# A change to a kernel

A Trainium2 kernel in raw Bass. Each change is traced through the code before it is run; then its result is given, and at the end why.

## The inputs

From the reference program:

~~~python
D_MODEL = 1024
BATCH = 1
SEQ = 512
DEPTH = 2
N_MEM = 256
N_MIXERS = 2
N_A = (DEPTH + 1) // 2
N_B = DEPTH // 2
MIX_WIDTH = D_MODEL
MEM_HEADS = 4
MEM_HEAD_DIM = MIX_WIDTH // 4 // MEM_HEADS
MEM_WIDTH = MEM_HEADS * MEM_HEAD_DIM
MIXER_WIDTH = MIX_WIDTH - MEM_WIDTH
GLA_HEADS = 4
GLA_DV = MIXER_WIDTH // GLA_HEADS
GLA_DK = GLA_DV // 2
GLA_HK = GLA_HEADS * GLA_DK
GLA_GATE_RANK = 16
GLA_GATE_TAU = 16.0
GLA_CHUNK = 64
GLA_IN = 2 * GLA_HK + MIXER_WIDTH + GLA_GATE_RANK + MEM_WIDTH + MIX_WIDTH
DIL_GROUPS = ((128, 1), (512, 4), (2048, 16))
DIL_HEADS = 6
DIL_HEAD_DIM = MIXER_WIDTH // DIL_HEADS
DIL_IN = len(DIL_GROUPS) * 3 * MIXER_WIDTH + MEM_WIDTH + MIX_WIDTH
ROPE_THETA = 500000.0
ROPE_DIM = DIL_HEAD_DIM // 4
NORM_EPS = 1e-6
GRID_W = 64
CTX_LEN = 256
HEAD_DIM = 64
ROPE_THETA_2 = 10000.0
Q_BLOCK = 128
RMS_EPS = 1e-6
H_A = 8
NOPE_A = 64
ROPE_A = 32
V_A = 64
Q_LORA = 384
KV_LORA = 256
H_B = 8
KV_B = 2
G_B = H_B // KV_B
H_C = 16
WIN_R = 8
WIN_C = 16
def setup_inputs(seed=0):
    out = dict(first_inputs(seed))
    for name, value in second_inputs(seed + 1).items():
        if name != "x":
            out[name + "_2"] = value
    return out
def setup_inputs(seed=0):
    import zlib
    import numpy as np
    out = dict(_drawn_inputs(seed))
    spreads = {}
    factors = {'mem_norm_w': 8.0,
     'gla_norm_w': 3.603,
     'norm_mix_2': 3.303,
     'mla_q_norm_2': 8.0,
     'mla_kv_norm_2': 3.005,
     'gqa_q_norm_2': 8.0,
     'gqa_k_norm_2': 7.578,
     'na_rpb_2': 6.588,
     'moe_b_rg_2': 5.02,
     'moe_b_re_2': 5.18}
    for name, (base, spread) in spreads.items():
        noise = np.random.default_rng([zlib.crc32(name.encode()), seed]).standard_normal(out[name].shape)
        drawn = base * np.exp(spread * noise) if base else spread * noise
        out[name] = __import__('jax').numpy.asarray(drawn.astype(out[name].dtype))
    for name, factor in factors.items():
        out[name] = (out[name] * factor).astype(out[name].dtype)
    return out
~~~

## The kernel

This version passes the check below. Parts that the changes do not touch are left out, as marked.

~~~python
from contextlib import ExitStack
import numpy as np
import concourse.bass as bass
from concourse import mybir
F32 = mybir.dt.float32
U32 = mybir.dt.uint32
ALU = mybir.AluOpType
ACT = mybir.ActivationFunctionType
AX = mybir.AxisListType.X
P = 128
D = 1024
KT = D // P
# ... lines 13 to 27 left out
class Marks:
    def __init__(self, counter, stage):
        self.counter, self.stage, self.sem, self.count = counter, stage, counter.sem, 0
    def up(self, key=None):
        s = self.counter
        s.count += 1
        self.count = s.count
        if key is not None:
            assert (self.stage, key) not in s.marks, (self.stage, s.name, key)
            s.marks[self.stage, key] = s.count
        return s.sem, s.unit
    def at(self, key):
        s = self.counter
        return s.sem, (1 if s.board.plan is None else s.board.plan[s.name][self.stage, key]) * s.unit
# ... lines 42 to 47 left out
    def sig(self, full, unit=1):
        if full not in self.views:
            stage, _, name = full.rpartition(".")
            if name not in self.counters:
                self.counters[name] = Signal(self, name, unit)
            assert self.counters[name].unit == unit, full
            self.views[full] = Marks(self.counters[name], stage)
        return self.views[full]
# ... lines 56 to 59 left out
def shape_constants():
# ... lines 61 to 63 left out
    c["ident"] = np.eye(P, dtype=np.float32)
# ... lines 65 to 74 left out
    half = 16
    inv = np.float32(500000.0) ** (-np.arange(half, dtype=np.float32) / np.float32(half))
# ... lines 77 to 90 left out
    cb, sb = axial(64)
# ... lines 92 to 115 left out
def build(nc, A, out, plan):
    ctx = ExitStack()
    with ctx:
        board = Board(nc, ctx, plan)
        sig, dma = board.sig, board.dma
        T, S, V, G, Q = nc.tensor, nc.scalar, nc.vector, nc.gpsimd, nc.sync
        named = {}
        def sb(stack, name, shape, dt=F32):
            named[name] = named.get(name, -1) + 1
            name = f"{name}_{named[name]}" if named[name] else name
            return stack.enter_context(nc.sbuf_tensor(name, shape, dt))
# ... lines 127 to 131 left out
        ident = sb(ctx, "ident", [P, P])
# ... lines 133 to 135 left out
        hrow = [hrows[:, n, :] for n in range(2)]
        eps_c = sb(ctx, "eps_c", [P, 1])
        cv = sb(ctx, "cv", [P, KT, 2])
        mods = nc.dram_tensor("mods", [2, 2, 6 * D], F32, kind="Internal").ap()
# ... lines 140 to 156 left out
        def mm_acc(out_ap, pairs):
            n = len(pairs)
            for j, (a, b) in enumerate(pairs):
# ... lines 160 to 170 left out
        def setup():
# ... lines 172 to 176 left out
            Q.dma_start(ident[:], A["c_ident"]).then_inc(*const_in.up("ident"))
# ... lines 178 to 191 left out
        class FirstNorm:
# ... lines 193 to 230 left out
            def tensor(self):
                for j in range(len(self.tiles)):
                    T.wait_ge(*f_rows.at((self.name, j)))
                    for g in range(2):
                        if j >= 2:
                            T.wait_ge(*(f_copied_s if g else f_copied_v).at((self.name, j - 2)))
                        for k in range(4):
                            ins = T.transpose(PS[:, self.banks[j % 2][g], k * P:(k + 1) * P],
                                              self.rows[j][:, (4 * g + k) * P:(4 * g + k + 1) * P], ident[:])
                        ins.then_inc(*f_turned.up((self.name, j, g)))
        lat_norm = FirstNorm("x", [X[:, CT + n, :] for n in range(LT)], gn0, [hrow[n % 2] for n in range(LT)], hT,
# ... lines 242 to 245 left out
        class Attention:
# ... lines 247 to 261 left out
            def groups(self, u):
                nb = u["n"] // P
                by_v = (lambda i: i == 1 and nb < 7) if self.v_copies is None else self.v_copies
                return [(i, g0, min(4, nb - g0), by_v(i)) for i, g0 in enumerate(range(0, nb, 4))]
# ... lines 266 to 273 left out
            def dve_score(self, u, x):
                src, w, st = self.src(u, x), self.Pr[x % self.n_p], self.stat[x % 4]
                V.wait_ge(*self.scores.at((self.name, x)))
                if u["bias"]:
# ... lines 278 to 280 left out
                    for k, (o, a, m) in enumerate(parts):
# ... lines 282 to 299 left out
            def pe_turn(self, u, x):
# ... lines 301 to 303 left out
                for i, g0, m, by_v in gs:
# ... lines 305 to 308 left out
                    for j in range(m):
                        ins = T.transpose(PS[:, self.pt_banks[i], j * P:(j + 1) * P],
                                          w[:, (g0 + j) * P:(g0 + j + 1) * P], ident[:])
# ... lines 312 to 344 left out
        def spread(first, last, steps):
            return [(first + k * (last - first + 1) // len(steps), f) for k, f in enumerate(steps)]
        def unit_order(items, per_item, steps, turn_first):
            total = items * per_item
            order = [[f for _, f in steps(0)]]
            later = [(at + (j - 1) * per_item, f) for j in range(1, items) for at, f in steps(j)]
            for x in range(-3, total):
                here = [("score", x + 3)] if x + 3 < total else []
                if 0 <= x + 1 < total:
                    here.append(("turn", x + 1))
# ... lines 355 to 358 left out
                order.append(here + [f for at, f in later if at == x])
            return order
# ... lines 361 to 370 left out
        def load_mem_w(layer, w_in, q_off, i):
            wkv = A["w_memkv"][layer]
            for j, (w, c) in enumerate(((w_in, q_off + P * i), (wkv, P * i), (wkv, P * i + 256))):
                Q.dma_start(mem_w(i)[j][:, :, 0, :], w_cols(w, c, P)).then_inc(
                    *w_mem_got[i].up(layer if j == 2 else None))
        def memory_attention(layer, more_loads):
            name = f"memory{layer}"
            UNITS = 2 * LT
            with ExitStack() as st:
# ... lines 380 to 394 left out
                order = [("project", 0), ("score", 0), ("score", 1), ("project", 1)]
                for x in range(UNITS):
                    order.append(("turn", x))
                    if x + 2 < UNITS:
                        order.append(("score", x + 2))
                    if x:
                        order.append(("values", x - 1))
                order.append(("values", UNITS - 1))
                def tensor():
                    for what, x in order:
# ... lines 405 to 419 left out
                        elif what == "score":
# ... lines 421 to 430 left out
                        elif what == "turn":
# ... lines 432 to 434 left out
                            for j in range(4):
                                ins = T.transpose(PS[:, T_BANK, j * P:(j + 1) * P],
                                                  Pr[x % 3][:, j // 2, j % 2 * P:(j % 2 + 1) * P], ident[:])
# ... lines 438 to 447 left out
                def scalar():
                    for what, x in order:
# ... lines 450 to 452 left out
                        elif what == "score":
# ... lines 454 to 461 left out
                        elif what == "turn":
# ... lines 463 to 466 left out
                def vector():
                    for what, x in order:
# ... lines 469 to 473 left out
                        elif what == "score":
# ... lines 475 to 482 left out
                        elif what == "turn":
# ... lines 484 to 505 left out
        def gate_project_norm(name, w_out, wg, tiles, last=None):
            nt = LT
            with ExitStack() as st:
# ... lines 509 to 523 left out
                def sync():
# ... lines 525 to 529 left out
                    else:
                        Q.dma_start(gains[0][:], bcast(A["final_norm_w"], D)).then_inc(*gains_in.up())
                        Q.dma_start(gains[1][:], bcast(mods[0, 0, D:2 * D], D)).then_inc(*gains_in.up())
                        Q.dma_start(gains[2][:], bcast(mods[0, 0, 0:D], D)).then_inc(*gains_in.up())
# ... lines 534 to 536 left out
                        Q.dma_start(cg[1], bcast(mods[0, 1, D:2 * D], D)).then_inc(*gains_in.up())
                        Q.dma_start(cg[2], bcast(mods[0, 1, 0:D], D)).then_inc(*gains_in.up(name))
                def turn(i):
                    n = tiles[i]
                    T.wait_ge(*gated.at((name, nt + n)))
                    for g in range(2):
                        if i:
                            T.wait_ge(*(copied_s if g else copied_v).at((name, i - 1)))
                        for k in range(4):
                            ins = T.transpose(PS[:, g, k * P:(k + 1) * P],
                                              OT[:, CT + n, (4 * g + k) * P:(4 * g + k + 1) * P], ident[:])
                        ins.then_inc(*turned.up((name, i, g)))
                def turn_normed(i):
                    T.wait_ge(*normed.at((name, i)))
                    for g in range(2):
                        if i:
                            T.wait_ge(*(n_copied_s if g else n_copied_v).at((name, i - 1)))
                        for k in range(4):
                            ins = T.transpose(PS[:, 2 + g, k * P:(k + 1) * P],
                                              hrow[i % 2][:, (4 * g + k) * P:(4 * g + k + 1) * P], ident[:])
                        ins.then_inc(*n_turned.up((name, i, g)))
                def turn_context(t):
                    T.wait_ge(*normed.at((name, "ctx", t)))
                    for g in range(2):
                        T.wait_ge(*((n_copied_s if g else n_copied_v).at((name, "ctx", 0)) if t else
                                    (copied_s if g else copied_v).at((name, nt - 1))))
                        for k in range(4):
                            ins = T.transpose(PS[:, g, k * P:(k + 1) * P],
                                              c_rows[:, t, (4 * g + k) * P:(4 * g + k + 1) * P], ident[:])
# ... lines 566 to 569 left out
                def tensor():
                    for x, (c, n) in enumerate(gates):
# ... lines 572 to 577 left out
                    turn(0)
                    turn(1)
                    T.wait_ge(*wo_got.at(name))
                    for i, n in enumerate(tiles):
# ... lines 582 to 588 left out
                        if i + 2 < nt:
                            turn(i + 2)
# ... lines 591 to 596 left out
                def root(i, src, a, z, up, junk):
                    for j, rows_ in enumerate(src):
# ... lines 599 to 613 left out
                def scalar():
                    for x, (c, n) in enumerate(gates):
# ... lines 616 to 624 left out
                    for i, n in enumerate(tiles):
# ... lines 626 to 660 left out
                def vector():
                    for x, (c, n) in enumerate(gates):
# ... lines 663 to 675 left out
                    for i, n in enumerate(tiles):
# ... lines 677 to 689 left out
                        h = hrow[i % 2]
# ... lines 691 to 711 left out
                return dict(turn=turn_rest,
                            lat=[n_copied_v.at((name, nt - 2)), n_copied_s.at((name, nt - 2))],
                            all=[n_copied_v.at((name, nt - 1)), n_copied_s.at((name, nt - 1))],
                            bank=lambda b: added.at((name, b)), projected=out_mm.at((name, nt - 1, 1)),
                            copied=[n_copied_v.at((name, "ctx", 1)), n_copied_s.at((name, "ctx", 1))])
        w_a = A["w_in_a"][0]
        def gla():
            DK, DV, NCH, H = 96, 192, SEQ // 64, 4
            with ExitStack() as st:
# ... lines 721 to 741 left out
                v_got, u_got, l_got, decay = sig("gla.v_s"), sig("gla_u"), sig("gla_l"), sig("gla_decay")
# ... lines 743 to 777 left out
                def tensor():
                    T.wait_ge(*const_in.at("ident"))
# ... lines 780 to 787 left out
                    for h in range(H):
# ... lines 789 to 807 left out
                        for n in range(LT):
                            ins = T.transpose(PS[:, 6, n * DK:(n + 1) * DK], gko[:, n * P:(n + 1) * P],
                                              ident[0:DK, 0:DK])
# ... lines 811 to 816 left out
                        T.wait_ge(*v_got.at(h))
# ... lines 818 to 830 left out
                def scalar():
# ... lines 832 to 838 left out
                    for h in range(H):
# ... lines 840 to 851 left out
                        for j in range(2):
                            S.copy(vv[:, 2 * j:2 * j + 2, :],
                                   PS[:, 3 + j, 0:2 * DV].rearrange("p (a b) -> p a b", a=2)).then_inc(
                                *v_got.up(h if j else None))
# ... lines 856 to 933 left out
        with ExitStack() as sg_:
            wg = gate_weights(sg_)
            memory_attention(0, lambda: load_gates("out0", wg, w_a, 1808))
            gate_project_norm("out0", A["w_out"][0], wg, list(range(LT)))
        def dilated():
            H, AW = 6, 256
            BLK, NC = AW // P, 6 * D // AW
            with ExitStack() as st:
# ... lines 942 to 944 left out
                qk2 = [[sb(st, f"qk{m}{g}", [P, 2, SEQ]) for g in range(3)] for m in range(2)]
                qk = [[[qk2[m][g][:, j, :] for j in range(2)] for g in range(3)] for m in range(2)]
                vg = [[sb(st, f"vg{m}{g}", [P, LT, P]) for g in range(3)] for m in range(2)]
                rt = sb(st, "rt", [32, 2, SEQ])
                SHARED = (7, 5)
# ... lines 950 to 963 stand in the diff
                    q_k, v_g = qk[h % 2], vg[h % 2]
                    for n in range(LT):
                        lo = max(n - 1, 0)
                        ranges = [(0, lo, n + 1), (1, 0, n + 1), (2, 0, n + 1)]
                        mcol = [(2 - (n + 1 - lo)) * P, (2 + LT - n - 1) * P, (2 + 2 * LT - n - 1) * P]
                        blocks = [(g, b) for g, a, z in ranges for b in range(a, z)]
                        def scores(o, n=n, blocks=blocks, q_k=q_k):
                            return [(o[:, x * P:(x + 1) * P], q_k[g][0][:, n * P:(n + 1) * P],
                                     q_k[g][1][:, b * P:(b + 1) * P]) for x, (g, b) in enumerate(blocks)]
                        def bias(src, dst, ranges=ranges, mcol=mcol):
                            at_, parts = 0, []
                            for (g, a, z), mc in zip(ranges, mcol):
                                wd = (z - a) * P
                                parts.append((dst[:, at_:at_ + wd], src[:, at_:at_ + wd], mask[:, mc:mc + wd]))
                                at_ += wd
# ... lines 979 to 982 left out
                def steps(h):
                    first = []
                    for g in range(3):
                        first += [("qk", (h, g, 0)), ("qk", (h, g, 1)), ("rope", (h, g))]
                    return spread(-3, 0, first) + spread(0, 1, [("v", (h, g)) for g in range(3)])
                order = []
                for x, here in enumerate(unit_order(H, LT, steps, False)):
# ... lines 990 to 996 stand in the diff
                        if lengthy[k] and beside:
# ... lines 998 to 1011 stand in the diff
                    Q.dma_start(mask[:], A["c_dil_mask"]).then_inc(*const.up())
                    Q.dma_start(cosT[:], A["c_dil_cos"]).then_inc(*const.up())
                    Q.dma_start(sinT[:], A["c_dil_sin"]).then_inc(*const.up("all"))
                    Q.wait_ge(*zeroed.last())
                    for k in range(2):
                        load_ada(k, 0)
                    for what, a in order:
                        if what == "rope":
                            h, g = a
                            Q.wait_ge(*qk_got.at((h, g, 1)))
# ... lines 1022 to 1028 left out
                                Q.wait_ge(*v_mm.at((h, g)))
                            if h + 1 < H:
                                load_dil_w(h + 1, g)
                            elif g < 2:
                                load_mem_w(1, w_b, 6912, g)
                        elif what == "ada" and a + 1 < NC:
# ... lines 1035 to 1044 stand in the diff
                        what, a = f
                        if what == "qk":
                            h, g, j = a
                            T.wait_ge(*w_got[g].at((h, g)))
                            mm_acc(bank_of(f), [(wq[g][:, k, j, :], hT[:, k, 0:SEQ]) for k in range(KT)]).then_inc(
                                *qk_mm.up(a))
                        elif what == "v":
                            h, g = a
                            bank = bank_of(f)
                            for n in range(LT):
                                ins = mm_acc(bank[:, n * P:(n + 1) * P],
                                             [(hT[:, k, n * P:(n + 1) * P], wq[g][:, k, 2, :]) for k in range(KT)])
                            ins.then_inc(*v_mm.up(a))
                        elif what == "ada":
                            bank = bank_of(f)
                            if a == 0:
# ... lines 1061 to 1076 stand in the diff
                                    T.wait_ge(*roped.at((a // LT, g)))
                            at.pe_score(units[a], a)
                        elif what == "turn":
                            at.pe_turn(units[a], a)
                        elif what == "values":
                            if a % LT == 0:
                                T.wait_ge(*v_got.at((a // LT, 2)))
                            at.pe_values(units[a], a)
# ... lines 1085 to 1093 stand in the diff
                            S.wait_ge(*qk_mm.at(a))
                            if h >= 2:
                                S.wait_ge(*at.scores.at(("dilated", (h - 1) * LT - 1)))
                            S.copy(qk[h % 2][g][j], bank).then_inc(*qk_got.up(a))
                        elif what == "v":
                            h, g = a
                            S.wait_ge(*v_mm.at(a))
                            if h >= 2:
                                S.wait_ge(*at.valued.at(("dilated", (h - 1) * LT - 1)))
# ... lines 1103 to 1116 stand in the diff
                            at.act_turn(units[a], a)
                        elif what == "values":
                            at.act_values(units[a], a)
# ... lines 1120 to 1132 stand in the diff
                            V.wait_ge(*swapped.at(a))
                            V.tensor_tensor(rt[:], rt[:], sinT[:].unsqueeze(1).to_broadcast([32, 2, SEQ]),
                                            ALU.mult).then_inc(*rope_step.up())
                            V.tensor_tensor(x, x, cosT[:].unsqueeze(1).to_broadcast([32, 2, SEQ]),
                                            ALU.mult).then_inc(*rope_step.up())
                            V.wait_ge(*rope_step.last())
                            V.tensor_tensor(x, x, rt[:], ALU.add).then_inc(*roped.up(a))
                        elif what == "score":
                            at.dve_score(units[a], a)
                        elif what == "turn":
                            at.dve_turn(units[a], a)
                sync()
                Q.wait_ge(*row_out.last())
# ... lines 1146 to 1149 left out
        flat = mods.rearrange("k v (q n) -> (k v q) n", n=192)
        m_all, b_all = hrow[0][:, 0:192], hrow[1][:, 512:704]
        b_got, biased, mods_out = dma("ada_bias"), sig("mods.normed"), dma("mods.stored")
# ... lines 1153 to 1202 left out
        def mixer_ab():
            with ExitStack() as st:
# ... lines 1205 to 1228 left out
                with ExitStack() as sw:
# ... lines 1230 to 1244 left out
                    with nc.allow_non_contiguous_dma("norm weights as columns"):
# ... lines 1246 to 1249 left out
                        for half in range(2):
                            r = slice(64 * half, 64 * half + 64)
                            Q.dma_start(gains[r, 5:6], A["gqa_q_norm_2"][0].rearrange("(p a) -> p a", a=1)).then_inc(
                                *ab_in.up())
                            Q.dma_start(gains[r, 6:7], A["gqa_k_norm_2"][0].rearrange("(p a) -> p a", a=1)).then_inc(
                                *ab_in.up("all" if half else None))
# ... lines 1256 to 1275 left out
                    def bank(i):
                        return 4 + i % 4
                    def tensor():
                        def bank_free(i):
                            if i < 4:
                                T.wait_ge(*left["bank"](4 + i))
                            else:
                                T.wait_ge(*p_got.at(key_of[i - 4]))
                        def project(i):
# ... lines 1285 to 1287 left out
                            mm_acc(PS[r, bank(i), 0:z - a], [(wx[:, k, c0:c0 + m], hT[:, k, a:z])
                                                             for k in range(KT)]).then_inc(*p_mm.up((nm, s)))
                        def sums(s):
                            a, z = SPANS[s]
                            for g, (js, summer, width) in enumerate(groups):
# ... lines 1293 to 1299 left out
                        def value(i):
                            what, n = jobs_all[i]
                            bank_free(i)
                            if what == "vb":
                                mm_acc(PS[:, bank(i), 0:P], [(hT[:, k, n * P:(n + 1) * P], wx[:, k, 800:928])
                                                             for k in range(KT)]).then_inc(*p_mm.up(("vb", n)))
                            else:
                                T.wait_ge(*normed.at((1 if n >= 3 else 0, 1)))
                                mm_acc(PS[:, bank(i), :], [(ckv[k][:, n * P:(n + 1) * P], wv[:, k, :])
# ... lines 1309 to 1314 left out
                        left["turn"]()
# ... lines 1316 to 1336 left out
                    def scalar():
                        def copy(i):
                            S.wait_ge(*p_mm.at(key_of[i]))
                            what, f = jobs_all[i]
                            if what == "part":
                                (nm, dst, r, c0, m), s = f
                                a, z = SPANS[s]
                                out_, in_ = dst[r, a:z], PS[r, bank(i), 0:z - a]
                            elif what == "vb":
                                out_, in_ = vb[:, f, :], PS[:, bank(i), 0:P]
                            else:
                                out_, in_ = va[:, f, :], PS[:, bank(i), :]
                            S.copy(out_, in_).then_inc(*p_got.up(key_of[i]))
                        def squares(s):
                            a, z = SPANS[s]
                            S.wait_ge(*p_got.last())
                            for g, (js, _, _) in enumerate(groups):
# ... lines 1354 to 1358 left out
                        def rooted(s):
                            a, z = SPANS[s]
                            for g, (js, _, width) in enumerate(groups):
# ... lines 1362 to 1417 left out
                with ExitStack() as sh:
# ... lines 1419 to 1441 left out
                    def steps(p):
# ... lines 1443 to 1447 left out
                        return [[("gq", (p, 0))], [("gq", (p, 1))], both("sum", ()), [], both("grope", ()), []]
                    order = [f for part in steps(0) for f in part]
                    for x in range(UNITS):
                        p, n = divmod(x, NT)
                        order.append(("score", x))
                        if x:
                            order.append(("late", x - 1))
                        if p + 1 < PAIRS:
                            order += steps(p + 1)[n]
                        if n % 2 and x >= 3:
                            order.append(("values", (x - 3) // 2))
                        order.append(("turn", x))
                    order += [("late", UNITS - 1), ("values", UNITS // 2 - 1)]
                    shared = [f for f in order if f[0] in ("q", "k", "rope", "gq", "sum", "grope", "values")]
                    W_BANK = {f: 6 + i % 2 for i, f in enumerate(shared)}
                    before = dict(zip(shared[2:], shared))
                    read_out = {"q": q_got, "k": k_got, "rope": r_step, "gq": q_got, "sum": ln_got, "grope": r_step,
# ... lines 1465 to 1485 left out
                    def tensor():
                        last_copy = {}
                        for f in order:
# ... lines 1489 to 1516 left out
                            elif what == "sum":
# ... lines 1518 to 1525 left out
                            elif what == "score":
# ... lines 1527 to 1552 left out
                            elif what in ("turn", "late"):
                                for i, (bank, blocks, by_v) in enumerate(groups(a)):
# ... lines 1555 to 1557 left out
                                    if bank in last_copy:
                                        T.wait_ge(*(PT_v if by_v else PT_s).at(last_copy[bank]))
                                    last_copy[bank] = (a, i)
                                    for c, (hd, j) in enumerate(blocks):
                                        ins = T.transpose(PS[:, bank, c * P:(c + 1) * P], Pr[:, hd, j * P:(j + 1) * P],
                                                          ident[:])
                                    ins.then_inc(*turned.up((a, i)))
                            elif what == "values":
# ... lines 1566 to 1575 left out
                                for u in range(2):
                                    for hd in range(2):
                                        one = stat[(2 * a + u) % 4][:, 6 + hd:7 + hd]
                                        ins = T.matmul(W[64 * hd:64 * hd + 64, (2 + u) * P:(3 + u) * P],
                                                       one.to_broadcast([P, 64]), ident[:], start=True, stop=True)
                                ins.then_inc(*valued.up(a))
                    def turned_copied_s(x, i):
                        bank, blocks, by_v = groups(x)[i]
# ... lines 1584 to 1586 left out
                        S.copy(PT[x // 2 % 2][blocks[0][0]][:, 0:4, x % 2 * P:(x % 2 + 1) * P],
                               PS[:, bank, :].rearrange("p (b q) -> p b q", b=4)).then_inc(*PT_s.up((x, i)))
                    def scalar():
                        for f in order:
# ... lines 1591 to 1616 left out
                            elif what == "sum" and a[1] == 1:
                                p = a[0]
                                for s in range(2):
                                    S.wait_ge(*summed.at((p, s)))
                                    S.activation(sq[s][:], PS[:, W_BANK[("sum", (p, s))], 0:NSPAN], ACT.Ln, bias=eps_c[:],
# ... lines 1622 to 1625 left out
                            elif what == "score":
# ... lines 1627 to 1635 left out
                            elif what == "turn":
# ... lines 1637 to 1654 left out
                    def vector():
                        for f in order:
# ... lines 1657 to 1669 left out
                            elif what == "sum" and a[1] == 1:
# ... lines 1671 to 1683 left out
                            elif what == "score":
# ... lines 1685 to 1693 left out
                            elif what == "turn":
# ... lines 1695 to 1698 left out
                                bank, blocks, _ = groups(x)[i]
# ... lines 1700 to 1703 left out
                                for hd in range(2):
                                    V.tensor_copy(PT[x // 2 % 2][hd][:, j0:j0 + 2, x % 2 * P:(x % 2 + 1) * P],
                                                  PS[:, bank, 2 * hd * P:2 * (hd + 1) * P].rearrange("p (b q) -> p b q", b=2)
# ... lines 1707 to 1721 left out
        class bias_builder:
            def __init__(self, s, bias_t):
                self.half = NH * NR // 2
# ... lines 1725 to 1733 left out
            def sync(self):
                half = self.half
# ... lines 1736 to 1738 left out
                for j in range(2):
                    Q.dma_start(self.rp[0:half, j, 0:31], flat[j * half:(j + 1) * half, :]).then_inc(*self.b_in.up())
# ... lines 1741 to 1745 left out
            def tensor(self, a, z):
                half = self.half
                if a == 0:
                    T.wait_ge(*self.b_in.at("all"))
                    for j in range(2):
                        ins = T.transpose(PS[0:32, 4, j * half:(j + 1) * half], self.rp[0:half, j, :],
                                          ident[0:half, 0:half])
# ... lines 1753 to 1759 left out
            def scalar(self, a, z):
                if a < 0:
                    S.wait_ge(*self.b_mm.at("rT"))
                    S.copy(self.rT[0:32, :], PS[0:32, 4, 0:2 * self.half]).then_inc(*self.r_got.up("rT"))
# ... lines 1764 to 1778 left out
        def neighbours(bias_t, spare):
            E = NH // 2
            with ExitStack() as st:
# ... lines 1782 to 1795 left out
                q_got, k_got, v_got = sig("na.q_s"), sig("na.k_v"), sig("na.v_s")
# ... lines 1797 to 1808 left out
                order = [("q", 0), ("k", (0, 0)), ("k", (0, 1))]
                for x in range(UNITS):
                    order += [("score", x)] + ([("late", x - 1)] if x else []) + pieces(x) + [("turn", x)]
                order += [("late", UNITS - 1), ("values", UNITS // 2 - 1)]
                V_TILES = [(0, 2), (2, NT)]
                shared = [f for f in order if f[0] in ("q", "k", "v", "values")]
                W_BANK = {f: 6 + n % 2 for n, f in enumerate(shared)}
                before = dict(zip(shared[2:], shared))
                def bank_free(f):
                    if f in before:
                        what, key = before[f]
                        T.wait_ge(*{"q": q_got, "k": k_got, "v": v_got, "values": attended}[what].at(key))
# ... lines 1821 to 1830 left out
                def tensor():
                    for f in order:
# ... lines 1833 to 1853 left out
                        elif what == "score":
# ... lines 1855 to 1866 left out
                        elif what in ("turn", "late"):
                            for i, (bank, blocks, by_v) in list(enumerate(groups(a)))[slice(0, 2) if what == "turn" else slice(2, 3)]:
# ... lines 1869 to 1877 left out
                                for c, (hd, j) in enumerate(blocks):
                                    ins = T.transpose(PS[:, bank, c * P:(c + 1) * P], Pr[:, hd, j * P:(j + 1) * P], ident[:])
                                ins.then_inc(*turned.up((a, i)))
                        else:
                            e, r = divmod(a, 2)
                            x = 2 * a + 1
                            if r == 0:
                                T.wait_ge(*v_got.at((e, 1)))
# ... lines 1886 to 1894 left out
                            for u in range(2):
                                for hd in range(2):
                                    one = stat[(2 * a + u) % 4][:, 6 + hd:7 + hd]
                                    ins = T.matmul(W[64 * hd:64 * hd + 64, (2 + u) * P:(3 + u) * P],
                                                   one.to_broadcast([P, 64]), ident[:], start=True, stop=True)
                            ins.then_inc(*valued.up(a))
                def turned_copied_s(x, i):
                    bank, blocks, by_v = groups(x)[i]
# ... lines 1903 to 1905 left out
                    S.copy(PT[x // 2 % 2][blocks[0][0]][:, 0:4, x % 2 * P:(x % 2 + 1) * P],
                           PS[:, bank, :].rearrange("p (b q) -> p b q", b=4)).then_inc(*PT_s.up((x, i)))
                def scalar():
                    for f in order:
# ... lines 1910 to 1915 left out
                        elif what == "v":
# ... lines 1917 to 1921 left out
                            S.copy(vv[e % 2][:, lo:hi, :].rearrange("p a b -> p (a b)"),
                                   PS[:, W_BANK[f], 0:(hi - lo) * P]).then_inc(*v_got.up(a))
                        elif what == "score":
# ... lines 1925 to 1931 left out
                        elif what == "turn":
# ... lines 1933 to 1941 left out
                def vector():
                    for f in order:
# ... lines 1944 to 1951 left out
                        elif what == "score":
# ... lines 1953 to 1966 left out
                        elif what == "turn":
# ... lines 1968 to 1987 left out
        def project_and_mix(layer, w_out, tiles, turned_in=None):
# ... lines 1989 to 1994 left out
            with ExitStack() as st:
# ... lines 1996 to 2009 left out
                def load_w(w, e, n, up):
                    order = "a (p t) m -> p (a t) m" if w < 2 else "a (t p) m -> p (a t) m"
                    Q.dma_start(W[w][n][:], dram[w][bass.ds(e, 1)].rearrange(order, p=P)).then_inc(*up)
# ... lines 2013 to 2046 left out
                def sync():
                    for c in range(2):
                        Q.dma_start(wo[c][:], w_cols(w_out, 512 * c, 512)).then_inc(*w_got[c].up(name))
                    for who in who_all:
                        Q.dma_start(rg[who], bcast(mods[layer, who, 2 * D:3 * D], D)).then_inc(*g_got.up((name, who)))
                    for who in who_all:
                        Q.dma_start(ms[who], bcast(mods[layer, who, 3 * D:4 * D], D)).then_inc(*m_got.up())
                        Q.dma_start(mg[who], bcast(mods[layer, who, 4 * D:5 * D], D)).then_inc(*m_got.up())
# ... lines 2055 to 2069 left out
                    for n in range(n_t):
# ... lines 2071 to 2075 left out
                        Q.dma_start(h_dram[n * P:(n + 1) * P, :], hrow[n % 2][:]).then_inc(*stored[n % 2].up((name, n)))
                def turn(n):
                    for g in range(2):
                        if n:
                            T.wait_ge(*(copied_s if g else copied_v).at((name, n - 1)))
                        for k in range(4):
                            ins = T.transpose(PS[:, g, k * P:(k + 1) * P],
                                              OT[:, tiles[n], (4 * g + k) * P:(4 * g + k + 1) * P], ident[:])
                        ins.then_inc(*turned.up((name, n, g)))
                def turn_normed(n):
                    T.wait_ge(*normed.at((name, n)))
                    for g in range(2):
                        if n:
                            T.wait_ge(*(n_copied_s if g else n_copied_v).at((name, n - 1)))
                        for k in range(4):
                            ins = T.transpose(PS[:, 2 + g, k * P:(k + 1) * P],
                                              hrow[n % 2][:, (4 * g + k) * P:(4 * g + k + 1) * P], ident[:])
# ... lines 2093 to 2209 left out
                def keyed(key, method, *args):
                    V.wait_ge(*step.last())
                    return method(*args).then_inc(*step.up((L,) + key))
# ... lines 2213 to 2336 left out
                def load_gates():
                    for who in who_all:
                        Q.dma_start(g2[who], bcast(mods[layer, who, 5 * D:6 * D], D)).then_inc(*g2_in.up((L, who)))
                    if last:
                        Q.dma_start(mg[0], bcast(A["norm_final_2"], D)).then_inc(*m2_in.up(L))
                    else:
                        for who in who_all:
                            Q.dma_start(ms[who], bcast(mods[1, who, 0:D], D)).then_inc(*m2_in.up())
                            Q.dma_start(mg[who], bcast(mods[1, who, D:2 * D], D)).then_inc(*m2_in.up())
                        Q.dma_start(hrow[1][:], bcast(A["norm_mix_2"][1], D)).then_inc(*m2_in.up(L))
# ... lines 2347 to 2562 left out
                with ExitStack() as sc:
# ... lines 2564 to 2666 left out
                    def vector():
                        V.wait_ge(*m2_in.at(L))
                        V.wait_ge(*g2_in.at((L, len(who_all) - 1)))
                        if not last:
                            build.vector(-1, 0)
                            for who in who_all:
                                V.scalar_tensor_tensor(mg[who], mg[who], 1.0, hrow[1][:], ALU.add, ALU.mult).then_inc(
# ... lines 2674 to 2726 left out
~~~

## The check

Each version is built for the chip and then run in the instruction-level simulator with its race detector on. The run must end, and the outputs must be finite and agree with the reference within bounds. A version can fail by a data race, a semaphore race, a deadlock, NaN or inf, wrong values, a read of memory that it has not written, or a refusal by the build. The simulator fills memory that was never written with NaN and refuses most reads of bytes that still belong to an earlier tile.

## Change 1, to the kernel above

~~~diff
--- before.py
+++ after.py
@@ -950,14 +950,13 @@
                 at = Attention("dilated", st, 10 * P, 4, [[0, 1, 2]], [3, 4, 3], 6, P, v_copies=lambda i: i == 1)
                 wa = [OT[:, 0:CT, :].rearrange("p a (b c) -> p (a b) c", c=AW), hT[:, :, SEQ:ALLT]]
                 cz = sb(st, "cz", [P, KT, 32])
-                sel = sb(st, "sel", [P, 2])
-                parts4 = hrow[0][:, 0:2 * AW]
-                m_row = [hrow[1][0:2, j * 2 * AW:(j + 1) * 2 * AW] for j in range(1)]
+                HW = AW // 2
+                m_row = [hrow[0][:, j * HW:(j + 1) * HW] for j in range(2)]
                 const, w_got, wa_got = dma("dil.const"), dil_w_got, [dma("ada.w3"), dma("ada.w4")]
                 qk_mm, qk_got, swapped = sig("dil.q_mm"), sig("dil.q_s"), dma("dil.swapped")
                 rope_step, roped = sig("dil.rope_step"), sig("dil.rope_done")
                 v_mm, v_got = sig("dil.v_mm"), sig("dil.v_s")
-                ada_mm, ada_got, sum_mm, sum_got = sig("ada_mm"), sig("ada_parts"), sig("ada_sum_mm"), sig("ada_rows")
+                ada_mm, ada_got = sig("ada_mm"), sig("ada_rows")
                 c_wide, row_out = sig("ada_c"), dma("ada_row_out")
                 units = []
                 for h in range(H):
@@ -990,7 +989,7 @@
                     c = x - 4
                     beside = []
                     if c >= 0:
-                        beside = [("ada", c), ("sum", c)]
+                        beside = [("ada", c)]
                     lengthy = [f[0] not in ("turn", "rope") for f in here]
                     for k, f in enumerate(here):
                         order.append(f)
@@ -998,14 +997,19 @@
                             m = -(-len(beside) // sum(lengthy[k:]))
                             order += beside[:m]
                             del beside[:m]
-                shared = [f for f in order if f[0] in ("qk", "v", "ada", "sum")]
+                shared = [f for f in order if f[0] in ("qk", "v", "ada")]
                 place = {f: (SHARED[i % 2], shared[i - 2] if i >= 2 else None) for i, f in enumerate(shared)}
                 def bank_of(f):
                     bank, last_user = place[f]
                     if last_user is not None:
                         what, key = last_user
-                        T.wait_ge(*{"qk": qk_got, "v": v_got, "ada": ada_got, "sum": sum_got}[what].at(key))
+                        T.wait_ge(*{"qk": qk_got, "v": v_got, "ada": ada_got}[what].at(key))
                     return PS[:, bank, :]
+                taken = list(order)
+                for i, f in enumerate(taken):
+                    if f[0] == "turn" and ("score", f[1] + 2) in taken[:i]:
+                        at_ = taken.index(("score", f[1] + 2))
+                        taken.insert(at_, taken.pop(i))
                 def load_ada(k, c):
                     Q.dma_start(wa[k], w_cols(A["w_ada_2"][k], c * AW, AW)).then_inc(*wa_got[k].up((k, c)))
                 def sync():
@@ -1035,10 +1039,14 @@
                             Q.wait_ge(*ada_mm.at(a))
                             for k in range(2):
                                 load_ada(k, a + 1)
-                        elif what == "sum":
-                            Q.wait_ge(*sum_got.at(a))
-                            Q.dma_start(mods[:, :, a * AW:(a + 1) * AW].rearrange("k v n -> v k n"),
-                                        m_row[0].rearrange("v (k n) -> v k n", k=2)).then_inc(*row_out.up(a))
+                        if what == "ada":
+                            Q.wait_ge(*ada_got.at(a))
+                            if a:
+                                Q.wait_ge(*row_out.at(a - 1))
+                            for j in range(4):
+                                k, lo = j // 2, a * AW + j % 2 * HW
+                                Q.dma_start(mods[k, :, lo:lo + HW], m_row[a % 2][32 * j:32 * j + 2, :]).then_inc(
+                                    *row_out.up(a if j == 3 else None))
                 def tensor():
                     T.wait_ge(*const.at("all"))
                     for f in order:
@@ -1061,16 +1069,12 @@
                                 T.wait_ge(*c_wide.at("cz"))
                             for k in range(2):
                                 T.wait_ge(*wa_got[k].at((k, a)))
-                                for half in range(2):
-                                    for j in range(4):
-                                        ins = T.matmul(bank[32 * j:32 * j + 32, k * AW:(k + 1) * AW],
-                                                       cz[:, 4 * half + j, :], wa[k][:, 4 * half + j, :],
-                                                       start=half == 0, stop=half == 1)
+                            for t in range(KT):
+                                for j in range(4):
+                                    ins = T.matmul(bank[32 * j:32 * j + 32, 0:HW], cz[:, t, :],
+                                                   wa[j // 2][:, t, j % 2 * HW:(j % 2 + 1) * HW],
+                                                   start=t == 0, stop=t == KT - 1)
                             ins.then_inc(*ada_mm.up(a))
-                        elif what == "sum":
-                            bank = bank_of(f)
-                            T.wait_ge(*ada_got.at(a))
-                            T.matmul(bank[0:2, :], sel[:], parts4, start=True, stop=True).then_inc(*sum_mm.up(a))
                         elif what == "score":
                             if a % LT == 0:
                                 for g in range(3):
@@ -1085,9 +1089,9 @@
                 def scalar():
                     S.wait_ge(*c_in.at("c"))
                     S.activation(cv[:], cv[:], ACT.Silu).then_inc(*c_silu.up("c"))
-                    for f in order:
+                    for f in taken:
                         what, a = f
-                        if what in ("qk", "v", "ada", "sum"):
+                        if what in ("qk", "v", "ada"):
                             bank = PS[:, place[f][0], :]
                         if what == "qk":
                             h, g, j = a
@@ -1103,14 +1107,9 @@
                             S.copy(vg[h % 2][g][:].rearrange("p a b -> p (a b)"), bank).then_inc(*v_got.up(a))
                         elif what == "ada":
                             S.wait_ge(*ada_mm.at(a))
-                            if a:
-                                S.wait_ge(*sum_mm.at(a - 1))
-                            S.copy(parts4, bank).then_inc(*ada_got.up(a))
-                        elif what == "sum":
-                            S.wait_ge(*sum_mm.at(a))
-                            if a:
-                                S.wait_ge(*row_out.at(a - 1))
-                            S.copy(m_row[0], bank[0:2, :]).then_inc(*sum_got.up(a))
+                            if a >= 2:
+                                S.wait_ge(*row_out.at(a - 2))
+                            S.copy(m_row[a % 2], bank[:, 0:HW]).then_inc(*ada_got.up(a))
                         elif what == "score":
                             at.act_score(units[a], a)
                         elif what == "turn":
@@ -1120,13 +1119,10 @@
                 def vector():
                     V.wait_ge(*const.at("all"))
                     V.memset(cz[:], 0.0).then_inc(*c_wide.up())
-                    for j in range(4):
-                        V.tensor_copy(sel[32 * j:32 * j + 32, :], ident[32 * j:32 * j + 32, 32 * j:32 * j + 2]).then_inc(
-                            *c_wide.up())
                     V.wait_ge(*c_wide.last())
                     V.wait_ge(*c_silu.at("c"))
                     V.tensor_copy(cz[:, :, 0:2], cv[:]).then_inc(*c_wide.up("cz"))
-                    for what, a in order:
+                    for what, a in taken:
                         if what == "rope":
                             h, g = a
                             x = qk2[h % 2][g][0:32, :, :]
~~~

### Trace

1. Hunks in diff order.
   - Setup: `sel`, `parts4` and the `hrow[1]` row are dropped. `HW` = 128, and `m_row` is two `[128, 128]` halves of `hrow[0][:, 0:256]`. `sum_mm`/`sum_got` go, and `ada_got` becomes signal `ada_rows`.
   - Order: `beside` holds one item, `("ada", c)`.
   - Shared banks: `shared` loses "sum", and a list `taken` is made with turns moved ahead of scores.
   - Sync: four DMAs per `a` go to `mods`, gated by `ada_got` and `row_out`.
   - Tensor: 32 matmuls per `ada` into `bank[32j:32j+32, 0:128]`; the sum matmul goes.
   - Scalar: iterates `taken`, with one copy per `ada` into `m_row[a % 2]`.
   - Vector: the `sel` copies go, and it iterates `taken`.

2. Matmul values. Previously each quadrant j held a partial sum over t = j and 4+j, and `sel` added the four quadrants. Now quadrant j sums all t = 0..7 for k = j//2 and columns `j % 2 * 128` onward. `cz[:, t, :]` is `[128, 32]` with two live columns, so rows 32j and 32j+1 hold v = 0, 1 and the other 30 rows are zero. The moving operand is `wa[j//2][:, t, lo:lo+128]` from a `[P, 8, 256]` view. Both `wa_got` waits run before the t loop, so neither operand is read early.

3. Do the four interleaved groups clear one another? `start=t == 0` fires once per j. The Trainium skill's PSUM page puts the zero region at bank × the quadrants written, and calls groups in different quadrants of one bank independent. Group j stays in quadrant j. All quadrants share one row tile (K = 128), so the row-tile collision does not arise. The last instruction, t=7 j=3, carries `ada_mm.up(a)`. The TensorE page states that matmuls complete in program order, so that increment covers all 32.

4. Copy. `S.copy(m_row[a % 2], bank[:, 0:HW])` is `[128,128]` to `[128,128]` in fp32. All 128 rows were written by the four quadrants of 32, so no unwritten PSUM is read. SBUF use shrinks by `sel`.

5. DMA mapping. j=0: k=0, lo=256a. j=1: k=0, lo=256a+128. j=2 and j=3: the same for k=1. The source `m_row[a % 2][32j:32j+2, :]` is `[2,128]`, as is `mods[k, :, lo:lo+128]`. For a=23 the last column is 5888+256 = 6144 = 6D. Coverage is complete and stays in bounds.

6. Reuse of `m_row` and the count on `row_out`. Each `a` adds 4·16 = 64, with the key on j=3.
   - a=0: Q waits `ada_got.at(0)` and issues; the sum reaches 64.
   - a=1: Q waits `row_out` ≥ 64, then issues.
   - a=2: S waits `row_out.at(0)` = 64 before overwriting half 0. Batch 1 could not start before batch 0 had fully landed, because Q waited for 64 first, so no increment of batch 1 fills in for batch 0.
   - a=23: S waits `at(21)` = 1408, and Q waits `at(22)` = 1472.
   - After `sync()`, `Q.wait_ge(*row_out.last())` is 1536, so `m_all = hrow[0][:, 0:192]` is filled and `mods` read only after all row stores.

7. First write to `hrow[0]`. It lies inside the bytes the old `parts4` covered, behind the same `S.wait_ge(*ada_mm.at(a))`. The old `sum_mm.at(a-1)` wait guarded PE's read of `parts4`; that reader no longer exists. `b_all` lies in `hrow[1]`, which this phase now leaves alone.

8. Building `taken`. `taken.insert(at_, taken.pop(i))` pops first and then inserts at an earlier index, so the length is unchanged and the enumeration continues at the right element. `unit_order` puts score x+3 before turn x+1, a distance of 2. The `beside` item goes after the first lengthy item. Middle trip x=5: order has score 8, ada 5, turn 6; taken has turn 6, score 8, ada 5. Turns 22 and 23 have no score 24 or 25 and stay put.

9. Does the split order deadlock? S at turn 6 waits for PE's turn 6, which follows PE's score 8 and ada 5.
   - PE score 8 needs score banks 0..2, released by V score 7, which precedes turn 6 in `taken`. It also needs `roped.at((2, g))`. The rope items for head 2 sit at earlier x, and Q issues their swaps before ada 5.
   - PE ada 5 needs the user two places back in `shared`. That item precedes score 8 in `order`, so S served it before turn 6.
   - Its weights were issued by Q at ada 4, before Q's block on `ada_got.at(4)`. S reaches ada 4 after turn 5 and score 7, both free of Q items behind ada 4.
   
   So no cycle appears. Bank 3 is reused inside a turn, and S copies group 0 before group 2. The slot waits of `act_turn` are left out. A wait on `values` of a unit two back would be met, since PE runs that before score 8.

10. First trips: scores 0 and 1, then x=-1 has score 2, turn 0; taken has turn 0, score 2. PE's score 2 needs score 1 read out, and V does that before turn 0. c runs 0..23 for x = 0..23, matching `NC` = 24. At x=23 only the values item remains, and ada 23 follows it.

11. Shared banks. The count is 36 + 18 + 24 = 78. ada(22) is index 76 in bank 7, and ada(23) is index 77 in bank 5. Within the phase each reuse behind an `ada` item waits on `ada_got`. At the end, old ada(23) in bank 7 was covered by PE's own wait in "sum" and only sum(23) in bank 5 was open. Now ada(22) in bank 7 also has no PE wait after it. Whether the next phase's first PE write touches bank 7 before waiting on S is in left-out lines, so nothing printed shows a conflict.

12. Vector. `memset` of `cz`, then `c_wide.last()`, then the copy with key "cz", which PE waits for at a=0. No remaining printed line names `sel`, `parts4` or `sum_got`. The rope chain is unchanged.

13. Weighing. The riskiest new access is S overwriting `m_row[a % 2]` while stores may still read it; `S.wait_ge(*row_out.at(a - 2))` together with Q's `row_out.at(a - 1)` closes it. The changed S and V order has no cycle in the printed lines. The residual doubt is the handover of bank 7 after the phase. The forecast is that the version should pass.

Verdict before the run: it passes the check (chance of passing: 83 in 100).

### Result

The version passed the check. It also gave the right result on a Trainium2 chip.

## Why change 1 passed

A near version failed with a semaphore race:

~~~text
SemaphoreRace: Activation (I-4525) waits for semaphore $180 s_ada_row_out >= 64, which can be met by SP (I-1680) (incremented it to 16), SP (I-1681) (incremented it to 32), SP (I-1682) (incremented it to 48), SP (I-1683) (incremented it to 64) and also by SP (I-1700) (incremented it to 80), SP (I-1701) (incremented it to 96), SP (I-1702) (incremented it to 112), SP (I-1703) (incremented it to 128): on hardware the wait may pass after either.
~~~

From that version to this one:

~~~diff
--- before.py
+++ after.py
@@ -1042,4 +1042,6 @@
                         if what == "ada":
                             Q.wait_ge(*ada_got.at(a))
+                            if a:
+                                Q.wait_ge(*row_out.at(a - 1))
                             for j in range(4):
                                 k, lo = j // 2, a * AW + j % 2 * HW
~~~

The riskiest place is the reuse of the two halves of `hrow[0]`. The Activation engine refills `m_row[a % 2]` behind `S.wait_ge(*row_out.at(a - 2))`, while four stores per `a` read those bytes and all count on `row_out`.

For a=2 the wait is for 4·16 = 64. `Q.wait_ge(*row_out.at(a - 1))` holds batch 1 until batch 0 has brought the full 64, so no increment of batch 1 can stand in for one of batch 0.

The near version lacks only that line and its `if a:`. Its message names the Activation wait on `s_ada_row_out >= 64`, which I-1680 to I-1683 (16 to 64) can meet, and also I-1700 to I-1703 (80 to 128). Those are likely batch 0 and batch 1. Half 0 could then be overwritten while a store of batch 0 still reads it; no run shows wrong data from this.

The rule is in the message and on the skill's DMA page: engines of two DMAs in flight on one semaphore can fill each other's count. Before the change, Activation's `row_out.at(a - 1)` before filling the single row, and Q's `sum_got.at(a)`, kept one store in flight.

The trace in hindsight. The forecast was right. Step 6 decided it: it counted 64 per batch and named Q's wait on `row_out.at(a - 1)` as what keeps batch 1 from filling in for batch 0, which is what the near version's message shows. Its values 64, 1408, 1472 and 1536 recount correctly, as do the 78 shared items in step 11. Steps 8 and 10 rest partly on left-out lines of `unit_order`, and step 9 on left-out score, turn and values code. Step 11 left the handover of bank 7 open; the pass, in the simulator and on the chip, shows no fault there, though the lines that order it stay unprinted. The pass likewise shows no deadlock from the new order in `taken`.

To carry over. When a store becomes double-buffered but keeps one DMA semaphore, check that the issuing queue waits for the previous batch's full count before starting the next, or that the next starts only after the consumer's wait for that count; a consumer's wait for the batch two back does not by itself identify which batch landed.
